# Per-tile loading of the last token group in the opening phase, with its squares and scales moved earlier

A Trainium2 kernel in raw Bass, reviewed for correctness before it was run.

## The reference

~~~python
import functools
import jax, jax.numpy as jnp
from jax import lax
import numpy as np
D_MODEL = 1024
BATCH = 1
SEQ = 128
DEPTH = 2
DEC_BATCH = 1
DEC_SEQ = 1024
PAST_LEN = 256
GRID_W = 64
N_EVEN = (DEPTH + 1) // 2
N_ODD = DEPTH // 2
MOD_CHUNKS = 6
EPS = 1e-6
CONV_DIM = D_MODEL // 2
CONV_W = 3
N_Q_HEADS = 8
N_KV_HEADS = 2
GQA_GROUP = N_Q_HEADS // N_KV_HEADS
HEAD_DIM = (D_MODEL // 2) // N_Q_HEADS
WINDOW = 128
ATTN_BLOCK = 128
ROPE_BASE = 10000.0
AB_IN = 3 * CONV_DIM + (N_Q_HEADS + 2 * N_KV_HEADS) * HEAD_DIM
AB_OUT = CONV_DIM + N_Q_HEADS * HEAD_DIM
GLA_HEADS = 4
GLA_DK = (D_MODEL // 2) // GLA_HEADS
GLA_DV = D_MODEL // GLA_HEADS
GLA_RANK = 16
GLA_GATE_NORM = 16.0
GLA_CHUNK = 64
GLA_IN = 2 * GLA_HEADS * GLA_DK + 2 * GLA_HEADS * GLA_DV + 2 * GLA_RANK
D_FF = 4 * D_MODEL
NEG_INF = -1e30
kernel_name = 'hybrid_diffusion_conv_swa_gla_step'
def rms_norm(x, g):
    xf = x.astype(jnp.float32)
    y = xf * lax.rsqrt(jnp.mean(xf * xf, axis=-1, keepdims=True) + EPS)
    return (y * g.astype(jnp.float32)).astype(x.dtype)
def modulation(cond, w, b):
    m = jax.nn.silu(cond) @ w + b
    return [t[:, None, :] for t in jnp.split(m, MOD_CHUNKS, axis=-1)]
def sq_relu_mlp(h, w1, w2):
    return jnp.square(jax.nn.relu(h @ w1)) @ w2
def adaln_layer(x, cond, mod_w, mod_b, norm_g, w1, w2, mixer):
    sh1, sc1, gt1, sh2, sc2, gt2 = modulation(cond, mod_w, mod_b)
    h = rms_norm(x, norm_g[0]) * (1 + sc1) + sh1
    mix, aux = mixer(h)
    x = x + gt1 * rms_norm(mix, norm_g[1])
    h = rms_norm(x, norm_g[2]) * (1 + sc2) + sh2
    x = x + gt2 * rms_norm(sq_relu_mlp(h, w1, w2), norm_g[3])
    return x, aux
def short_conv(u, w):
    n = u.shape[1]
    pad = CONV_W // 2
    up = jnp.pad(u, ((0, 0), (pad, pad), (0, 0)))
    out = up[:, 0:n] * w[0]
    for i in range(1, CONV_W):
        out = out + up[:, i:i + n] * w[i]
    return out
def axial_rope(x):
    n = x.shape[1]
    rows = n // GRID_W
    pos_r = jnp.repeat(jnp.arange(rows), GRID_W)
    pos_c = jnp.tile(jnp.arange(GRID_W), rows)
    half = HEAD_DIM // 2
    quarter = half // 2
    inv = ROPE_BASE ** (-(jnp.arange(quarter, dtype=jnp.float32) * 2.0 / half))
    def rot(xa, pos):
        ang = pos.astype(jnp.float32)[:, None] * inv[None, :]
        cos = jnp.cos(ang)[None, :, None, :].astype(x.dtype)
        sin = jnp.sin(ang)[None, :, None, :].astype(x.dtype)
        x1, x2 = xa[..., :quarter], xa[..., quarter:]
        return jnp.concatenate([x1 * cos - x2 * sin, x2 * cos + x1 * sin], axis=-1)
    return jnp.concatenate([rot(x[..., :half], pos_r), rot(x[..., half:], pos_c)], axis=-1)
def sink_softmax(logits, sink):
    sb = jnp.broadcast_to(sink[:, :, None, None], logits.shape[:-1] + (1,))
    p = jax.nn.softmax(jnp.concatenate([logits, sb], axis=-1), axis=-1)
    return p[..., :-1]
def ctx_attention(q, k, v, sink):
    b, s = q.shape[:2]
    nb = s // ATTN_BLOCK
    scale = HEAD_DIM ** -0.5
    qb = q.reshape(b, nb, ATTN_BLOCK, N_KV_HEADS, GQA_GROUP, HEAD_DIM).swapaxes(0, 1)
    sink_f = sink.astype(jnp.float32).reshape(N_KV_HEADS, GQA_GROUP)
    def one_block(qblk):
        sc = jnp.einsum('bqhgd,bkhd->bhgqk', qblk, k, preferred_element_type=jnp.float32) * scale
        p = sink_softmax(sc, sink_f).astype(v.dtype)
        return jnp.einsum('bhgqk,bkhd->bqhgd', p, v)
    o = lax.map(one_block, qb)
    return o.swapaxes(0, 1).reshape(b, s, N_Q_HEADS * HEAD_DIM)
def latent_attention(q, k, v, k_ctx, v_ctx, sink):
    b, n = q.shape[:2]
    nb = n // ATTN_BLOCK
    scale = HEAD_DIM ** -0.5
    qb = q.reshape(b, nb, ATTN_BLOCK, N_KV_HEADS, GQA_GROUP, HEAD_DIM)
    def bands(t):
        tp = jnp.pad(t, ((0, 0), (ATTN_BLOCK, ATTN_BLOCK), (0, 0), (0, 0)))
        tp = tp.reshape(b, nb + 2, ATTN_BLOCK, N_KV_HEADS, HEAD_DIM)
        return jnp.concatenate([tp[:, :-2], tp[:, 1:-1], tp[:, 2:]], axis=2)
    kb, vb = bands(k), bands(v)
    blk = jnp.arange(nb)[:, None, None]
    qi = jnp.arange(ATTN_BLOCK)[None, :, None]
    kj = jnp.arange(3 * ATTN_BLOCK)[None, None, :]
    qpos = blk * ATTN_BLOCK + qi
    kpos = (blk - 1) * ATTN_BLOCK + kj
    valid = (jnp.abs(kpos - qpos) <= WINDOW) & (kpos >= 0) & (kpos < n)
    s_loc = jnp.einsum('bnqhgd,bnkhd->bnhgqk', qb, kb, preferred_element_type=jnp.float32) * scale
    s_loc = jnp.where(valid[None, :, None, None], s_loc, NEG_INF)
    s_ctx = jnp.einsum('bnqhgd,bphd->bnhgqp', qb, k_ctx, preferred_element_type=jnp.float32) * scale
    sink_f = sink.astype(jnp.float32).reshape(N_KV_HEADS, GQA_GROUP)
    p = sink_softmax(jnp.concatenate([s_loc, s_ctx], axis=-1), sink_f).astype(v.dtype)
    n_loc = 3 * ATTN_BLOCK
    o = (jnp.einsum('bnhgqk,bnkhd->bnqhgd', p[..., :n_loc], vb)
         + jnp.einsum('bnhgqp,bphd->bnqhgd', p[..., n_loc:], v_ctx))
    return o.reshape(b, n, N_Q_HEADS * HEAD_DIM)
def ab_split(h, w_in, conv_w):
    b, n, _ = h.shape
    z = h @ w_in
    c = CONV_DIM
    qd = N_Q_HEADS * HEAD_DIM
    kd = N_KV_HEADS * HEAD_DIM
    gate_b, gate_c, xin = z[..., :c], z[..., c:2 * c], z[..., 2 * c:3 * c]
    o = 3 * c
    q = z[..., o:o + qd].reshape(b, n, N_Q_HEADS, HEAD_DIM)
    k = z[..., o + qd:o + qd + kd].reshape(b, n, N_KV_HEADS, HEAD_DIM)
    v = z[..., o + qd + kd:].reshape(b, n, N_KV_HEADS, HEAD_DIM)
    conv_out = gate_b * short_conv(gate_c * xin, conv_w)
    return conv_out, q, k, v
def ab_context_mixer(h, w_in, conv_w, sink, w_out):
    conv_out, q, k, v = ab_split(h, w_in, conv_w)
    attn = ctx_attention(q, k, v, sink)
    return jnp.concatenate([conv_out, attn], axis=-1) @ w_out, (k, v)
def ab_latent_mixer(h, k_ctx, v_ctx, w_in, conv_w, sink, w_out):
    conv_out, q, k, v = ab_split(h, w_in, conv_w)
    attn = latent_attention(axial_rope(q), axial_rope(k), v, k_ctx.astype(v.dtype), v_ctx.astype(v.dtype), sink)
    return jnp.concatenate([conv_out, attn], axis=-1) @ w_out, None
def gla_split(h, w_in, gate_w, gate_b):
    b, n, _ = h.shape
    z = h @ w_in
    qk = GLA_HEADS * GLA_DK
    vd = GLA_HEADS * GLA_DV
    q = z[..., :qk]
    k = z[..., qk:2 * qk]
    v = z[..., 2 * qk:2 * qk + vd]
    og = z[..., 2 * qk + vd:2 * qk + 2 * vd]
    rf = z[..., 2 * qk + 2 * vd:2 * qk + 2 * vd + GLA_RANK]
    rb = z[..., 2 * qk + 2 * vd + GLA_RANK:]
    def heads(t, d):
        return t.reshape(b, n, GLA_HEADS, d).transpose(0, 2, 1, 3)
    def log_gate(r, i):
        return jax.nn.log_sigmoid((r @ gate_w[i] + gate_b[i]).astype(jnp.float32)) / GLA_GATE_NORM
    return (heads(q, GLA_DK) * GLA_DK ** -0.5, heads(k, GLA_DK), heads(v, GLA_DV), og,
            heads(log_gate(rf, 0), GLA_DK), heads(log_gate(rb, 1), GLA_DK))
def gla_chunk_scan(q, k, v, g, s0):
    b, hh, n, _ = q.shape
    nc = n // GLA_CHUNK
    def chunks(t):
        return t.astype(jnp.float32).reshape(b, hh, nc, GLA_CHUNK, t.shape[-1]).transpose(2, 0, 1, 3, 4)
    causal = jnp.tril(jnp.ones((GLA_CHUNK, GLA_CHUNK), dtype=bool))[:, :, None]
    def step(S, inp):
        qc, kc, vc, gc = inp
        bc = jnp.cumsum(gc, axis=2)
        o = jnp.einsum('bhcd,bhde->bhce', qc * jnp.exp(bc), S)
        diff = bc[:, :, :, None, :] - bc[:, :, None, :, :]
        decay = jnp.exp(jnp.where(causal, diff, -jnp.inf))
        att = jnp.einsum('bhid,bhijd->bhij', qc, decay * kc[:, :, None, :, :])
        o = o + jnp.einsum('bhij,bhje->bhie', att, vc)
        bl = bc[:, :, -1:, :]
        S = (jnp.exp(bl[:, :, 0, :])[..., None] * S
             + jnp.einsum('bhcd,bhce->bhde', kc * jnp.exp(bl - bc), vc))
        return S, o
    S, o = lax.scan(step, s0.astype(jnp.float32), (chunks(q), chunks(k), chunks(v), chunks(g)))
    return o.transpose(1, 2, 0, 3, 4).reshape(b, hh, n, GLA_DV), S
def gla_mixer(q, k, v, og, gf, gb, s0f, s0b, norm_g, w_out):
    b, _, n, _ = q.shape
    of, sf = gla_chunk_scan(q, k, v, gf, s0f)
    rev = lambda t: jnp.flip(t, axis=2)
    ob, sb = gla_chunk_scan(rev(q), rev(k), rev(v), rev(gb), s0b)
    o = (of + rev(ob)).transpose(0, 2, 1, 3)
    o = rms_norm(o, norm_g).reshape(b, n, GLA_HEADS * GLA_DV).astype(og.dtype) * jax.nn.silu(og)
    return o @ w_out, sf, sb
def gla_context_mixer(h, w_in, gate_w, gate_b, norm_g, w_out):
    q, k, v, og, gf, gb = gla_split(h, w_in, gate_w, gate_b)
    s0 = jnp.zeros((h.shape[0], GLA_HEADS, GLA_DK, GLA_DV), jnp.float32)
    out, sf, sb = gla_mixer(q, k, v, og, gf, gb, s0, s0, norm_g, w_out)
    return out, (sf, sb)
def gla_latent_mixer(h, s0f, s0b, w_in, gate_w, gate_b, norm_g, w_out):
    q, k, v, og, gf, gb = gla_split(h, w_in, gate_w, gate_b)
    out, _, _ = gla_mixer(q, k, v, og, gf, gb, s0f, s0b, norm_g, w_out)
    return out, None
def setup_inputs(seed: int = 0) -> dict:
    key = jax.random.key(seed)
    ks = jax.random.split(key, 24)
    f32 = jnp.float32
    def nrm(k, shape, s):
        return jax.random.normal(k, shape, f32) * s
    return {
        'x_prompt': nrm(ks[0], (BATCH, SEQ, D_MODEL), 1.0),
        'x_sample': nrm(ks[1], (DEC_BATCH, DEC_SEQ, D_MODEL), 1.0),
        'cache_k': nrm(ks[2], (DEC_BATCH, N_EVEN, PAST_LEN, N_KV_HEADS, HEAD_DIM), 1.0),
        'cache_v': nrm(ks[3], (DEC_BATCH, N_EVEN, PAST_LEN, N_KV_HEADS, HEAD_DIM), 1.0),
        'state_fwd': nrm(ks[4], (DEC_BATCH, N_ODD, GLA_HEADS, GLA_DK, GLA_DV), 0.5),
        'state_bwd': nrm(ks[5], (DEC_BATCH, N_ODD, GLA_HEADS, GLA_DK, GLA_DV), 0.5),
        'c': nrm(ks[6], (DEC_BATCH, D_MODEL), 1.0),
        'c_ctx': nrm(ks[7], (D_MODEL,), 1.0),
        'mod_w': nrm(ks[8], (DEPTH, D_MODEL, MOD_CHUNKS * D_MODEL), D_MODEL ** -0.5),
        'mod_b': nrm(ks[9], (DEPTH, MOD_CHUNKS * D_MODEL), 0.02),
        'norm_g': 1.0 + nrm(ks[10], (DEPTH, 4, D_MODEL), 0.05),
        'ab_w_in': nrm(ks[11], (N_EVEN, D_MODEL, AB_IN), D_MODEL ** -0.5),
        'conv_w': nrm(ks[12], (N_EVEN, CONV_W, CONV_DIM), CONV_W ** -0.5),
        'attn_sink': nrm(ks[13], (N_EVEN, N_Q_HEADS), 1.0),
        'ab_w_out': nrm(ks[14], (N_EVEN, AB_OUT, D_MODEL), AB_OUT ** -0.5),
        'gla_w_in': nrm(ks[15], (N_ODD, D_MODEL, GLA_IN), D_MODEL ** -0.5),
        'gla_gate_w': nrm(ks[16], (N_ODD, 2, GLA_RANK, GLA_HEADS * GLA_DK), GLA_RANK ** -0.5),
        'gla_gate_b': nrm(ks[17], (N_ODD, 2, GLA_HEADS * GLA_DK), 0.1),
        'gla_norm_g': 1.0 + nrm(ks[18], (N_ODD, GLA_DV), 0.05),
        'gla_w_out': nrm(ks[19], (N_ODD, GLA_HEADS * GLA_DV, D_MODEL), (GLA_HEADS * GLA_DV) ** -0.5),
        'mlp_w1': nrm(ks[20], (DEPTH, D_MODEL, D_FF), D_MODEL ** -0.5),
        'mlp_w2': nrm(ks[21], (DEPTH, D_FF, D_MODEL), D_FF ** -0.5),
    }
def reference(x_prompt, x_sample, cache_k, cache_v, state_fwd, state_bwd, c, c_ctx,
              mod_w, mod_b, norm_g, ab_w_in, conv_w, attn_sink, ab_w_out,
              gla_w_in, gla_gate_w, gla_gate_b, gla_norm_g, gla_w_out, mlp_w1, mlp_w2):
    x = x_prompt
    cond_ctx = c_ctx[None, :]
    ks, vs, sfs, sbs = [], [], [], []
    for l in range(DEPTH):
        j = l // 2
        if l % 2 == 0:
            mixer = functools.partial(ab_context_mixer, w_in=ab_w_in[j], conv_w=conv_w[j],
                                      sink=attn_sink[j], w_out=ab_w_out[j])
        else:
            mixer = functools.partial(gla_context_mixer, w_in=gla_w_in[j], gate_w=gla_gate_w[j],
                                      gate_b=gla_gate_b[j], norm_g=gla_norm_g[j], w_out=gla_w_out[j])
        x, aux = adaln_layer(x, cond_ctx, mod_w[l], mod_b[l], norm_g[l], mlp_w1[l], mlp_w2[l], mixer)
        if l % 2 == 0:
            ks.append(aux[0])
            vs.append(aux[1])
        else:
            sfs.append(aux[0])
            sbs.append(aux[1])
    y_prompt = x
    new_cache_k = jnp.stack(ks, axis=1)
    new_cache_v = jnp.stack(vs, axis=1)
    new_state_fwd = jnp.stack(sfs, axis=1)
    new_state_bwd = jnp.stack(sbs, axis=1)
    x = x_sample
    for l in range(DEPTH):
        j = l // 2
        if l % 2 == 0:
            mixer = functools.partial(ab_latent_mixer, k_ctx=cache_k[:, j], v_ctx=cache_v[:, j],
                                      w_in=ab_w_in[j], conv_w=conv_w[j], sink=attn_sink[j], w_out=ab_w_out[j])
        else:
            mixer = functools.partial(gla_latent_mixer, s0f=state_fwd[:, j], s0b=state_bwd[:, j],
                                      w_in=gla_w_in[j], gate_w=gla_gate_w[j], gate_b=gla_gate_b[j],
                                      norm_g=gla_norm_g[j], w_out=gla_w_out[j])
        x, _ = adaln_layer(x, c, mod_w[l], mod_b[l], norm_g[l], mlp_w1[l], mlp_w2[l], mixer)
    y_sample = x
    return (y_prompt, y_sample, new_cache_k, new_cache_v, new_state_fwd, new_state_bwd)
_drawn_inputs = setup_inputs
def setup_inputs(seed=0):
    import zlib
    import numpy as np
    out = dict(_drawn_inputs(seed))
    spreads = {}
    factors = {'cache_k': 3.552,
     'cache_v': 3.131,
     'state_fwd': 25.86,
     'state_bwd': 29.274,
     'attn_sink': 8.0,
     'gla_norm_g': 8.595}
    for name, (base, spread) in spreads.items():
        noise = np.random.default_rng([zlib.crc32(name.encode()), seed]).standard_normal(out[name].shape)
        drawn = base * np.exp(spread * noise) if base else spread * noise
        out[name] = __import__('jax').numpy.asarray(drawn.astype(out[name].dtype))
    for name, factor in factors.items():
        out[name] = (out[name] * factor).astype(out[name].dtype)
    return out
~~~

## The kernel before

This version passed the check below.

Parts that the change does not touch are left out, as marked.

~~~python
from contextlib import ExitStack, contextmanager
import numpy as np
import concourse.bass as bass
from concourse import mybir
ALU = mybir.AluOpType
ACT = mybir.ActivationFunctionType
F32 = mybir.dt.float32
F32R = mybir.dt.float32r
U8 = mybir.dt.uint8
AX_X = mybir.AxisListType.X
P = 128
D = 1024
DC = D // P
TILES = 9
TOK = TILES * P
GROUPS = 3
GT = TILES // GROUPS
GN = GT * P
LAT = TOK - P
EPS = 1e-6
KINDS = 6
CONV = D // 2
CC = CONV // P
HD = 64
PAST = 256
FF = 4 * D
NF = FF // P
AB_IN = 2304
GH = 4
DV = 256
RANK = 16
ZR = 2 * RANK
GLA_IN = 3104
GATE_NORM = 16.0
LEVELS = [64, 32, 16, 8, 4, 2, 1]
SLOTS = 4
UNIT_BANKS = 2
MODS = 5
MOD_ROWS = 32
PARTS = 6
PIECES_HELD = 2 * SLOTS
PRODUCTS = 7
JOBS = FF // (2 * P)
BAND = 1e30
# ... lines 45 to 70 left out
def build(nc, io):
    base = 16512
    Q = TILES * D * 4
    RA, RB, RC, RD = (base + i * Q for i in range(4))
    RW = base + 4 * Q
    PANEL = D * 4
    RS = RW + 3 * SLOTS * PANEL
    RK = RS + 9248
    def at(name, shape, dt, offset):
        return nc.alloc_sbuf_tensor_at(name, shape, dt, offset=offset)
    x_in = at("x_in", [P, TILES, D], F32, RB)
    mod_w = [[at(f"mod_w{x}{i}", [P, 2, CONV], F32, (RA, RC)[i // 4] + 18432 * x + 4096 * (i % 4)) for i in range(DC)]
             for x in range(2)]
# ... lines 84 to 128 left out
    HG = DC * GN * 4
    TAIL = 2 * HG
# ... lines 131 to 141 left out
    HALF = 6144
# ... lines 143 to 218 left out
    with ExitStack() as ctx:
        ps = ctx.enter_context(nc.psum_tensor("ps", [P, 8, 512], F32))
        psf = ps[:, :, :].rearrange("p b n -> p (b n)")
        def sem(name):
            return ctx.enter_context(nc.semaphore(name))
        const_in = sem("const_in")
        landed = [sem(f"landed{i}") for i in range(DC + MODS)]
        mod_landed = landed[0:DC]
        modp_landed = landed[DC:DC + MODS]
        hid_out, HID_BASE = landed[0:4], 32
# ... lines 229 to 245 left out
        kc_read = sem("kc_read")
        first_in = [sem(f"first_in{i}") for i in range(GROUPS)]
        mod_rows = sem("mod_rows")
        dve_set = sem("dve_set")
# ... lines 250 to 330 left out
        diag_ready = sem("diag_ready")
        khn_t = sem("khn_t")
        khn_ready = sem("khn_ready")
        ob_ready = sem("ob_ready")
        ob_taken = sem("ob_taken")
        upd_ready = sem("upd_ready")
        st_ready = sem("st_ready")
        st_in = sem("st_in")
        stf_in = sem("stf_in")
        st_out = sem("st_out")
        o_ready = sem("o_ready")
        o_sum = sem("o_sum")
        o_sq = sem("o_sq")
        o_rcp = sem("o_rcp")
        o_gate = sem("o_gate")
        o_nrm = sem("o_nrm")
        ot_ready = sem("ot_ready")
        gm_hi = sem("gm_hi")
        gm_lo = sem("gm_lo")
        dec_ready = sem("dec_ready")
        gla_free = sem("gla_free")
        y_scaled = sem("y_scaled")
        pool_sum = sem("pool_sum")
        ek_ready = sem("ek_ready")
        k0_ready = sem("k0_ready")
        block = ctx.enter_context(nc.Block())
        N_CONST = 6
        O_BANK, TURN_BANK, ROWS_BANK, ROPE_BANK, KC_BANK = 3, 3, 2, 7, 5
        ROUNDS = 2 * KINDS - 2
        LATE = ROUNDS * DC
        IN_PANELS = 2 + 4 + 3 * CC
        UNITS = IN_PANELS * GROUPS
        CONV_UNIT = 6 * GROUPS
        PAIRS = 4 * TILES
        FIRST_USED = 2 * DC
        FRONT = ([(g, c) for half in range(2) for g in range(2) for c in range(CC * half, CC * (half + 1))]
                 + [(2, c) for c in range(DC)])
        second_landed = [(first_in[0], 32), (first_in[1], 16), (cond_in, 48), (const_in, 16 * N_CONST)]
        second_landed += [(mod_landed[b], 16) for b in range(DC - len(second_landed))]
        TURN_RING = (5, 6, 7, 3)
        RING = len(TURN_RING)
        TURN_MODS, COND_BANK = 4, 4
        PIECES = 2 * GROUPS
        MIXED = [(g, part) for g in range(GROUPS) for part in (1, 0)]
        MIX_CHUNKS = tuple(range(CC, DC)) + tuple(range(CC))
        OUT_SLOTS = ((0, 1, 2), (3, 0, 1), (2, 0, 1))
        OUT_ORDER = ((0, 1, 2), (1, 2, 0), (1, 2, 0))
        OUT_USES = [sum(s.count(i) for s in OUT_SLOTS) for i in range(GT + 1)]
        TURNS = [0] + list(range(TILES - 1, 0, -1))
        NL = len(LEVELS)
        WIDE = 2
        FINE = NL - WIDE
        def updates_done(n):
            return n if n < TILES else TILES - 1 + 2 * (n - TILES + 1)
        def own_tiles(b):
            return [0] if b == 0 else [x for x in (b - 1, b, b + 1) if 1 <= x < TILES]
        def pair_of_unit(u):
            return u - CONV_UNIT if u >= CONV_UNIT else None
        def pair_width(p):
            b = p // 4
            return (len(own_tiles(b)) + (2 if b else 0)) * P
        def s_bank(u):
            return psf[:, (4 + 2 * u) * 512:(6 + 2 * u) * 512]
        def weights(p):
            return (prob_0, prT_0) if p < 4 else (prob, prT)
        def wide(x):
            return x[:, :, :].rearrange("p t n -> p (t n)")
        mod_unit = [u for u in range(2, CONV_UNIT) for _ in range(2)]
        for s in range(UNITS - CONV_UNIT):
            late_burst = s // 3 % 3 == 2
            last = s >= UNITS - CONV_UNIT - 3
            mod_unit += [CONV_UNIT + s] * ((2, 2, 0) if last else (0, 2, 2) if late_burst else (2, 1, 1))[s % 3]
        assert len(mod_unit) == LATE
        def mods_after(u):
            return [k for k in range(LATE) if mod_unit[k] == u]
# ... lines 406 to 430 left out
        TURNED = ((1, (0,), (1,)), (1, (2,), (3,)), (1, (4,), (5, 6)), (1, (7,), ()), (2, (), (0, 1)), (2, (2,), (3, 4)),
                  (2, (5,), (6,)), (2, (7,), ()))
        Z_FIRST = 12
# ... lines 434 to 438 left out
        OP_PANELS = GROUPS * DC
        FEEDS_TO_GLA = IN_PANELS + OP_PANELS + 2 * NF + 7 * JOBS // 2 + 9 + 2 * OP_PANELS
        FEEDS_TO_PAIRS = [IN_PANELS + OP_PANELS + 2 * NF, FEEDS_TO_GLA + OP_PANELS + 2 * NF]
        PASSES = (0, JOBS, 2 * JOBS, 5 * JOBS // 2, 3 * JOBS)
        HELD = 7 * JOBS // 2
        MLP_USES = 6
        ACC_AFTER_GLA_IN = OUT_USES[GT - 1] + MLP_USES + 2 * GROUPS
# ... lines 446 to 452 left out
        POSTS = {(0, 3): 0, (3, 3): 1, (5, 3): 2}
# ... lines 454 to 459 left out
        SECOND = tuple(c + CC * k for c in range(CC) for k in range(2))
# ... lines 461 to 488 left out
        def _(sp):
            T = Tally()
# ... lines 491 to 496 left out
            def feed(pieces, slot=None):
# ... lines 498 to 501 left out
                sp.sem_inc(sp_gate, 1)
                for lo, up, c0, c1, src in pieces:
                    landed_in[s] += 16
                    dst = p_raw[s][lo:up, c0:c1] if c1 == DC else p_raw[s][lo:up, :, c0:c1]
                    sp.dma_start(dst, src).then_inc(pan_in[s], 16)
            def out_rows(layer, c):
                if layer:
                    src = io["gla_w_out"][0][P * c:P * (c + 1), :]
                elif c < CC:
                    src = io["ab_w_out"][0][P * c:P * (c + 1), :]
                else:
                    for u in range(2):
                        r = CONV + 4 * HD * u + HD * (c - CC)
                        yield HD * u, HD * (u + 1), 0, DC, io["ab_w_out"][0][r:r + HD, :].rearrange("p (c n) -> p c n", n=P)
                    return
                yield 0, P, 0, DC, src.rearrange("p (c n) -> p c n", n=P)
            def columns(w, f):
                return w.rearrange("(k p) (f n) -> f p k n", p=P, n=P)[f]
            def in_panel(p):
                w_in = io["ab_w_in"][0]
                if p < 2:
                    feed([(0, P, 0, DC, columns(w_in[:, 4 * CONV:4 * CONV + 2 * P], p))], p % 3)
                elif p < 6:
                    qw = w_in[:, 3 * CONV:4 * CONV].rearrange("(k p) (u j n) -> u j p k n", p=P, u=2, n=HD)
                    feed([(0, P, HD * u, HD * (u + 1), qw[u, p - 2]) for u in range(2)], p % 3)
                else:
                    i, part = divmod(p - 6, 3)
                    part = (1, 2, 0)[part]
                    feed([(0, P, 0, DC, columns(w_in[:, part * CONV:(part + 1) * CONV], i))], p % 3)
            def late_mod(k):
                if k >= MODS:
                    sp.wait_ge(modp_used, FIRST_USED + k - MODS + 1)
                layer, kind = divmod(k // DC + 2, KINDS)
                b = k % DC
                src = io["mod_w"][layer][P * b:P * (b + 1), kind * D:(kind + 1) * D]
                sp.dma_start(mod_p[k % MODS][:], src).then_inc(modp_landed[k % MODS], 16)
            def first_mod(half, b):
                src = io["mod_w"][0][P * b:P * (b + 1), 0:2 * D].rearrange("p (a h n) -> p a h n", a=2, h=2)
                if half:
                    sp.wait_ge(*second_landed[b])
                    sp.dma_start(mod_w[1][b][:], src[:, :, 1, :]).then_inc(second_landed[b][0], 16)
                else:
                    sp.dma_start(mod_w[0][b][:], src[:, :, 0, :]).then_inc(mod_landed[b], 16)
            def first_x(n):
                if n == 0:
                    sp.dma_start(x_in[:, 0, :], io["x_prompt"][0]).then_inc(first_in[0], 16)
                    sp.dma_start(x_in[:, 1:3, :], io["x_sample"][0, 0:2 * P].rearrange("(t p) d -> p t d", p=P)).then_inc(
                        first_in[0], 16)
                else:
                    sp.dma_start(x_in[:, 3 * n:3 * n + 3, :], io["x_sample"][0, GN * n - P:GN * (n + 1) - P].rearrange(
                        "(t p) d -> p t d", p=P)).then_inc(first_in[n], 16)
            first_x(0)
            first_x(1)
            for b in range(DC):
                first_mod(0, b)
            in_panel(0)
            for b in range(DC):
                first_mod(1, b)
            first_x(2)
            in_panel(1)
            for k in range(MODS):
                late_mod(k)
            for dst, src in ((cosT[:], io["c_cos"]), (sinT[:], io["c_sin"]), (rot[:], io["c_rot"])):
                sp.dma_start(dst, src).then_inc(rope_in, 16)
            for dst, src in ((kc_n[:], io["cache_k"][0, 0].rearrange("(t p) h d -> p t (h d)", p=P)),
                             (v_c[:], io["cache_v"][0, 0].rearrange("(t p) h d -> p t (h d)", p=P)),
                             (band[:, 0, :], io["c_band"][:, 0, :]), (band[:, 2, :], io["c_band"][:, 1, :])):
                sp.dma_start(dst, src).then_inc(att_in, 16)
            for u in range(UNITS):
                if u % GROUPS == 0 and u // GROUPS + 2 < IN_PANELS:
                    in_panel(u // GROUPS + 2)
                for k in mods_after(u):
                    if k + MODS < LATE:
                        late_mod(k + MODS)
            for p in range(3):
                feed(out_rows(0, out_chunk(0, p)))
            sp.wait_ge(modp_used, FIRST_USED + LATE)
            sp.sem_inc(pan_used, 1)
            feed(out_rows(0, out_chunk(0, 3)))
            def load_x(layer, n):
                if layer == 0:
                    if n == 0:
                        sp.dma_start(xt[0][:, 0, :], io["x_prompt"][0]).then_inc(x_loaded[0], 16)
                        sp.dma_start(xt[0][:, 1:3, :], io["x_sample"][0, 0:2 * P].rearrange("(t p) d -> p t d", p=P)).then_inc(
                            x_loaded[0], 16)
                    else:
                        sp.dma_start(xt[0][:, 3 * n:3 * n + 3, :], io["x_sample"][0, GN * n - P:GN * (n + 1) - P].rearrange(
                            "(t p) d -> p t d", p=P)).then_inc(x_loaded[n], 16)
                else:
# ... lines 591 to 600 left out
            def mlp_panels(layer):
# ... lines 602 to 636 left out
                def rows_in(n):
# ... lines 638 to 641 left out
                    if kind == 0:
                        sp.dma_start(p_raw[s][:], w2[2 * j]).then_inc(pan_in[s], 16)
                    elif kind == 1:
                        sp.dma_start(p_raw[s][:, CC:DC], w2[2 * j + 1][:, CC:DC]).then_inc(pan_in[s], 16)
                    else:
# ... lines 647 to 732 left out
        FACTORS = len(factor_at)
# ... lines 734 to 750 left out
        E_BANK = (2, 7)
# ... lines 752 to 791 left out
        def _(pool):
            T = Tally()
# ... lines 794 to 820 left out
        @block.scalar
        def _(act):
            T = Tally()
            def small(dst, src):
                act.dma_start(dst, src).then_inc(const_in, 16)
            small(rows1[0:96, :], io["mod_b"].rearrange("l (r n) -> (l r) n", n=P))
            small(rows2[0:64, :], io["norm_g"].rearrange("l i (r n) -> (l i r) n", n=P))
            small(rows2[64:72, :], io["gla_gate_b"].rearrange("a d (r n) -> (a d r) n", n=P))
            small(rows2[72:74, :], io["gla_norm_g"].rearrange("a (r n) -> (a r) n", n=P))
            small(rows2[74:86, :], io["conv_w"].rearrange("a w (r n) -> (a w r) n", n=P))
            small(sink[:], io["attn_sink"].partition_broadcast(P).rearrange("p a h -> p (a h)"))
            def own(ins):
                ins.then_inc(act_own, 1)
                act.wait_ge(act_own, T.next(act_own))
            act.wait_ge(dve_set, 3)
            act.wait_ge(cond_turned, 1)
            nc.scalar.activation(csil[:, :, 0:2], ps[:, COND_BANK, 0:16].rearrange("p (c k) -> p k c", c=2),
                                 ACT.Silu).then_inc(csil_ready, 1)
            turned = [0]
            def turn_take(bank, g, layer, kind, c, hi=None):
                act.wait_ge(tr_done, T.next(tr_done))
                n = turned[0]
                turned[0] += 1
                if n >= 2:
                    act.wait_ge(h_ready, n - 1)
                for out in ([h32[n % 2][:]] if hi is None else [h32[n % 2][:], hi]):
                    for lo, up, cond in conds(g):
                        last = nc.scalar.activation(out[:, lo * P:up * P], ps[:, bank, lo * P:up * P], ACT.Identity,
                                                    bias=mods[:, layer, kind, c, cond:cond + 1],
                                                    scale=mods[:, layer, kind + 1, c, cond:cond + 1])
                last.then_inc(tr_read, 1)
            def panel_split_hi(s, pieces=1, width=P):
                act.wait_ge(pan_in[s], T.next(pan_in[s], 16 * pieces))
                nc.scalar.activation(p_hi[s][:, :, 0:width], p_raw[s][:, :, 0:width], ACT.Copy).then_inc(pan_hi, 1)
            def first_square(g, tiles=range(GT)):
                for t in tiles:
                    i = GT * g + t
                    if t == 0:
                        act.wait_ge(first_in[g], 32 if g == 0 else 16)
                    own(nc.scalar.activation(junk_n[:], x_in[:, i, :], ACT.Square, scale=1.0 / 32,
                                             accum_out=st_n[:, 1, 3, 0, i:i + 1]))
                    nc.scalar.activation(st_n[:, 1, 3, 1, i:i + 1], st_n[:, 1, 3, 0, i:i + 1], ACT.Sqrt,
                                         bias=eps[:, 0:1]).then_inc(pre_root, 1)
            def late_rows(q):
                act.wait_ge(modp_used, FIRST_USED + DC * (q + 1))
                if q:
                    act.wait_ge(mod_turned, 2 + q)
                nc.scalar.activation(mod_r[:], ps[:, ROWS_BANK, 0:256], ACT.Copy).then_inc(mod_rows, 1)
            def unit_take(u):
                p, n = divmod(u, GROUPS)
                b = u % UNIT_BANKS
                cols = slice(GN * n, GN * (n + 1))
                src = ps[:, b, 0:GN]
                act.wait_ge(unit_done, u + 1)
                if p < 6:
                    dst = k_t[:, cols] if p == 0 else v_t[:, cols] if p == 1 else q_t[:, p - 2, cols]
                    nc.scalar.activation(dst, src, ACT.Copy, scale=1.0 if p < 2 else HD ** -0.5).then_inc(unit_read, 1)
                    return
                i, part = divmod(p - 6, 3)
                if part == 1:
                    if i:
                        act.wait_ge(conv_y, i)
                    else:
                        act.wait_ge(u_clear, 1)
                    if n == 0:
                        nc.scalar.activation(u_cv[:, 1:P + 1], ps[:, b, 0:P], ACT.Copy)
                        nc.scalar.activation(u_cv[:, P + 3:GN + 3], ps[:, b, P:GN], ACT.Copy).then_inc(unit_read, 1)
                    else:
                        nc.scalar.activation(u_cv[:, GN * n + 3:GN * (n + 1) + 3], src, ACT.Copy).then_inc(unit_read, 1)
                    return
                if part == 2:
                    act.wait_ge(conv_u, GROUPS * i + n + 1)
                elif i:
                    act.wait_ge(conv_m, GROUPS * (i - 1) + n + 1)
                nc.scalar.activation(c_cv[:, cols], src, ACT.Copy).then_inc(unit_read, 1)
            def mod_sums(half):
                act.wait_ge(modp_used, DC * (half + 1))
                cols = slice(256 * half, 256 * (half + 1))
                nc.scalar.activation(mod_a[:, cols], ps[:, ROWS_BANK, cols], ACT.Copy).then_inc(mod_rows, 1)
            def first_take(n):
                g, c = FRONT[n]
                turn_take(TURN_RING[n % RING], g, 0, 0, c, h0[g][0][:, c, :] if act_makes_hi(g, c) else None)
            first_square(0)
            first_square(1)
            mod_sums(0)
            panel_split_hi(0)
            act.wait_ge(mods_ready, 1)
            for n in range(DC):
                first_take(n)
            mod_sums(1)
            act.wait_ge(mods_ready, 2)
            for n in range(DC, 2 * DC):
                first_take(n)
                if DC < n < DC + 4:
                    first_square(2, (n - DC - 1,))
            panel_split_hi(1)
            unit_take(0)
            for n in range(2 * DC, 3 * DC):
                first_take(n)
                if n == 2 * DC + RING - 1:
                    unit_take(1)
            def exps(p):
                x = smx[:, p % 2]
                out, n = weights(p)[0], pair_width(p)
                for u in range(2):
                    act.wait_ge(s_max, 2 * p + u + 1)
                    nc.scalar.activation(wide(out[u])[:, 0:n], s_bank(u)[:, 0:n], ACT.Exp, bias=x[:, 1, u:u + 1],
                                         accum_out=x[:, 2, u:u + 1])
                    head = p % 4 + 4 * u
                    nc.scalar.activation(x[:, 3, u:u + 1], sink[:, head:head + 1], ACT.Exp,
                                         bias=x[:, 1, u:u + 1]).then_inc(s_exp, 1)
            def turned_weights(p):
                n = pair_width(p)
                for u in range(2):
                    act.wait_ge(pt_ready, 2 * p + u + 1)
                    last = nc.scalar.activation(wide(weights(p)[1][u])[:, 0:n], s_bank(u)[:, 0:n], ACT.Copy)
                last.then_inc(pt_a, 1)
            def output_take(p):
                b, j = divmod(p, 4)
                act.wait_ge(pv_ready, p + 1)
                nc.scalar.activation(q_t[:, j, b * P:(b + 1) * P], ps[:, O_BANK, 2 * P:3 * P], ACT.Copy).then_inc(ao_taken, 1)
            def mixed_hi(i):
                g, part = MIXED[i]
                cols = slice(GN * g, GN * (g + 1))
                if part == 0:
                    act.wait_ge(conv_m, GROUPS * (CC - 1) + g + 1)
                    act.wait_ge(cache_out, 32)
                    nc.scalar.activation(conv_hi[:, :, cols], conv_f[:, :, cols], ACT.Copy).then_inc(mix_hi, 1)
                else:
                    if g:
                        act.wait_ge(ao_taken, PAIRS)
                    nc.scalar.activation(at_hi[g][:], q_t[:, :, cols], ACT.Copy).then_inc(mix_hi, 1)
# ... lines 953 to 1000 left out
            def pre_square(layer, part, g):
                for t in range(GT):
                    i = 3 * g + t
                    if part:
                        act.wait_ge(x_new, T.next(x_new))
                    elif t == 0:
                        act.wait_ge(x_new, T.next(x_new, GT))
                    own(nc.scalar.activation(junk_n[:], xt[layer][:, i, :], ACT.Square, scale=1.0 / 32,
# ... lines 1009 to 1128 left out
            def pairs(layer):
# ... lines 1130 to 1135 left out
                for j in range(JOBS):
                    for step in range(PRODUCTS):
# ... lines 1138 to 1147 left out
                        if j + 1 < JOBS:
                            round_piece(layer, j + 1, step)
                        elif step in (4, 6):
                            round_held(layer, step // 2 - 2)
                        if (j, step) == (0, 5):
# ... lines 1153 to 1298 left out
            def exp_factor(kind, tile, level=0):
# ... lines 1300 to 1306 left out
                if kind in ("k1", "q0"):
                    nc.scalar.activation(out, (bc_b if kind == "k1" else bc_f)[:, tile], ACT.Exp, scale=s).then_inc(e_ready, 1)
                elif kind == "q1":
                    r = gap_at[(kind, tile, 0)]
                    act.wait_ge(d_ready, r + 1)
# ... lines 1312 to 1421 left out
        def _(dve):
            T = Tally()
            V = nc.vector
# ... lines 1425 to 1432 left out
            def split_lo(s, width=P):
                dve.wait_ge(pan_hi, T.next(pan_hi))
                V.tensor_tensor(p_lo[s][:, :, 0:width], p_raw[s][:, :, 0:width], p_hi[s][:, :, 0:width].bitcast(F32),
                                ALU.subtract).then_inc(pan_lo, 1)
            def first_scale(g, tiles=range(GT)):
                for t in tiles:
                    i = GT * g + t
                    r = st_n[:, 1, 3, 2, i:i + 1]
                    dve.wait_ge(pre_root, T.next(pre_root))
                    own(V.reciprocal(r, st_n[:, 1, 3, 1, i:i + 1]))
                    V.tensor_scalar(x_in[:, i, :], x_in[:, i, :], r, None, ALU.mult).then_inc(xn_ready, 1)
            turned = [0]
            def turn_split(h, c, hi_made=False):
                n = turned[0]
                turned[0] += 1
                dve.wait_ge(tr_read, T.next(tr_read))
                if not hi_made:
                    own(V.tensor_scalar(h[0][:, c, :], h32[n % 2][:], 1.0, None, ALU.mult))
                V.tensor_tensor(h[1][:, c, :], h32[n % 2][:], h[0][:, c, :].bitcast(F32), ALU.subtract).then_inc(h_ready, 1)
            first_scale(0)
            first_scale(1)
            dve.wait_ge(vec_turned, 1)
            V.tensor_copy(vec1[:, 0:96], ps[:, 7, 0:96]).then_inc(vec_copied, 1)
            V.tensor_copy(vec2[:, 0:86], ps[:, 7, P:P + 86]).then_inc(vec_copied, 1)
            dve.wait_ge(vec_copied, 2)
            for layer in range(2):
                bias = vec1[:, 48 * layer:48 * (layer + 1)].rearrange("p (a c) -> p a c", c=DC).unsqueeze(3)
                last = V.tensor_copy(mods[:, layer], bias.broadcast_to([P, KINDS, DC, 2]))
            own(last)
            def weigh(layer, kind, norm, plus, c0=0, c1=DC):
                g = vec2[:, 32 * layer + 8 * norm + c0:32 * layer + 8 * norm + c1].unsqueeze(2).broadcast_to([P, c1 - c0, 2])
                x = mods[:, layer, kind, c0:c1]
                return V.scalar_tensor_tensor(out=x, in0=x, scalar=plus, in1=g, op0=ALU.add, op1=ALU.mult)
            def first_add(half):
                dve.wait_ge(mod_turned, half + 1)
                for kind in range(2):
                    m = mods[:, 0, kind, CC * half:CC * (half + 1)].rearrange("p (j i) k -> p j i k", i=2)
                    x = ps[:, TURN_MODS, 256 * half:256 * (half + 1)].rearrange("p (i j r) -> p j i r", i=2, j=4)
                    last = V.tensor_tensor(m, x[:, 2 * kind:2 * kind + 2, :, 0:2], m, ALU.add)
                own(last)
                weigh(0, 1, 0, 1.0, CC * half, CC * (half + 1)).then_inc(mods_ready, 1)
            def first_split(n):
                g, c = FRONT[n]
                turn_split(h0[g], c, act_makes_hi(g, c))
            first_add(0)
            split_lo(0)
            for n in range(DC):
                first_split(n)
            first_add(1)
            for n in range(DC, 3 * DC):
                first_split(n)
                if DC + 1 < n < DC + 5:
                    first_scale(2, (n - DC - 2,))
                if n == 2 * DC - 1:
                    split_lo(1)
            dve.wait_ge(h_ready, GROUPS * DC)
            V.memset(u_cv[:], 0.0).then_inc(u_clear, 1)
            dve.wait_ge(u_clear, 1)
            def late_add(q):
                dve.wait_ge(mod_turned, q + 3)
                x = ps[:, TURN_BANK, 0:256].rearrange("p (i j r) -> p j i r", i=2, j=4)[:, :, :, 0:2]
                layer, kind = divmod(q + 2, KINDS)
                m = mods[:, layer, kind].rearrange("p (j i) k -> p j i k", i=2)
                V.tensor_tensor(m, x, m, ALU.add).then_inc(mod_added, 1)
            def rope(r):
                x, cols = rope_piece(r)
                if r == 0:
                    dve.wait_ge(rope_in, 48)
                dve.wait_ge(rope_mm, r + 1)
                V.tensor_tensor(rt2[:], ps[:, ROPE_BANK, :], sinT[:, cols], ALU.mult).then_inc(rope_read, 1)
                own(V.tensor_tensor(x, x, cosT[:, cols], ALU.mult))
                dve.wait_ge(rope_read, r + 1)
                V.tensor_tensor(x, x, rt2[:], ALU.add).then_inc(rope_done, 1)
                dve.wait_ge(rope_done, r + 1)
            def conv(u):
                i, part, n = (u - CONV_UNIT) // 9, (u - CONV_UNIT) // 3 % 3, u % GROUPS
                cols = slice(GN * n, GN * (n + 1))
                w = [vec2[:, 74 + CC * a + i:75 + CC * a + i] for a in range(3)]
                if part == 1:
                    for v in (u, u - GROUPS):
                        dve.wait_ge(*reads(v))
                    for d0, s0, m in ([(1, 0, P), (P + 3, P, GN - P)] if n == 0 else [(GN * n + 3, GN * n, GN)]):
                        last = V.tensor_tensor(u_cv[:, d0:d0 + m], u_cv[:, d0:d0 + m], c_cv[:, s0:s0 + m], ALU.mult)
                    last.then_inc(conv_u, 1)
                    if n == 2:
                        dve.wait_ge(conv_u, GROUPS * (i + 1))
                        own(V.tensor_scalar(y_cv[:], u_cv[:, 0:1154], w[0], None, ALU.mult))
                        own(V.scalar_tensor_tensor(out=y_cv[:], in0=u_cv[:, 1:1155], scalar=w[1], in1=y_cv[:],
                                                   op0=ALU.mult, op1=ALU.add))
                        V.scalar_tensor_tensor(out=y_cv[:], in0=u_cv[:, 2:1156], scalar=w[2], in1=y_cv[:],
# ... lines 1523 to 1722 left out
            def sum_weights(layer, j, i):
# ... lines 1724 to 1729 left out
                if i == 0:
                    dve.wait_ge(w_in[j % 2], W_BASE + 16 * (JOBS // 2 * layer + j // 2 + 1))
                elif i == 1:
                    dve.wait_ge(w_summed, n + 1)
                out, x, y, op = ((w_sum[0][:], w_block(j, 1, 0), w_block(j, 1, 1), ALU.add),
# ... lines 1735 to 1799 left out
            LEFT, RIGHT = slice(0, D // 2), slice(D // 2, D)
            def pass_read(layer, kind, t):
# ... lines 1802 to 1804 left out
                if kind == 1:
                    last = V.tensor_tensor(xn[:, t, :], pp[layer][:, t, :], x, ALU.add)
                elif kind == 2:
                    last = V.tensor_tensor(xn[:, t, LEFT], xn[:, t, LEFT], x[:, RIGHT], ALU.add)
                elif kind == 3:
                    V.tensor_tensor(xn[:, t, LEFT], xn[:, t, LEFT], x[:, LEFT], ALU.add)
                    last = V.tensor_tensor(xn[:, t, RIGHT], u_sum[:, t, :], x[:, LEFT], ALU.add)
# ... lines 1812 to 1819 left out
            def pairs(layer):
# ... lines 1821 to 1829 left out
                for j in range(JOBS):
                    for step in range(PRODUCTS):
# ... lines 1832 to 1842 left out
                        if j + 1 < JOBS:
# ... lines 1844 to 1848 left out
                            split_piece(layer, j + 1, step)
                        elif step in (3, 5):
                            sum_held(layer, step // 2 - 1)
                            split_rows(layer, step // 2 - 1)
# ... lines 1853 to 1971 left out
            def scale(kind, tile, level=0):
# ... lines 1973 to 1975 left out
                if kind in ("S", "M"):
# ... lines 1977 to 1980 left out
                    out, x = xx[level % 2][0 if kind == "S" else 1][:], (gk if kind == "S" else gq)[:, tile]
                elif kind == "k1":
                    if a:
                        dve.wait_ge(khn_t, a)
                    out, x = kh[:], gk[:, tile]
                elif kind == "q1":
                    if a > 1:
                        dve.wait_ge(ob_ready, a)
# ... lines 1989 to 2016 left out
            for a, tile in enumerate(TURNS):
                for level in range(NL):
# ... lines 2019 to 2021 left out
                    if level > WIDE:
                        place(a, level - 1)
                    elif level == 0 and a:
                        place(a - 1, NL - 1)
                    if level == 1 and a:
# ... lines 2027 to 2108 left out
        def _(pe):
            T = Tally()
            M = nc.tensor
# ... lines 2112 to 2117 left out
            def first_turn(g, c):
# ... lines 2119 to 2124 left out
                for t in range(GT):
                    last = turn(ps[:, b, t * P:(t + 1) * P], x_in[:, GT * g + t, c * P:(c + 1) * P])
                last.then_inc(tr_done, 1)
            late = [0]
# ... lines 2129 to 2223 left out
            def first_mod(half, b):
# ... lines 2225 to 2227 left out
                else:
                    pe.wait_ge(mod_landed[b], 16)
                for j in range(4):
                    last = M.matmul(ps[32 * j:32 * j + MOD_ROWS, ROWS_BANK, 256 * half:256 * (half + 1)], csil[:, b, :],
# ... lines 2232 to 2261 left out
            for u in range(UNITS):
# ... lines 2263 to 2265 left out
                if pair:
                    unit(u, lambda c: output(pair - 1) if c == 3 else None)
                elif u >= GROUPS:
                    unit(u)
                if u == 2:
# ... lines 2271 to 2405 left out
            def pair_products(layer, j):
                n = JOBS * layer + j
                before = JOBS * layer + j - 2
                for step in range(PRODUCTS):
                    pe.wait_ge(piece_lo, PRODUCTS * n + step + 1)
                    which = (0, 1, 2, 1, 0, 1, 2)[step]
                    if step < 3:
                        if j == 0:
                            pe.wait_ge(*((up_read[0], T.last(up_read[0]) + 1), (up_read[1], T.last(up_read[1]) + 1),
                                         (acc_read[0], acc_uses[0]))[which])
                        elif j == 1:
                            pe.wait_ge(*((acc_read[0], acc_uses[0]), (acc_read[1], acc_uses[1]), (acc_read[1], acc_uses[1]))[which])
                        else:
                            pe.wait_ge(*((c_relu, 4 * before + 1), (c_summed, 5 * before + 4), (c_summed, 5 * before + 5))[which])
                    elif step == 4:
                        pe.wait_ge(p1_copied, n + 1)
                    else:
# ... lines 2423 to 2604 left out
            def gram(a, i, stationary, moving):
                if i == 0 and a:
                    pe.wait_ge(gram_taken, FINE * a - 1)
                elif i == 3 and a:
                    pe.wait_ge(gram_taken, FINE * a)
                elif i == 4:
                    pe.wait_ge(diag_ready, a + 1)
                elif i > 4:
                    pe.wait_ge(gram_taken, FINE * a + i - 2 - WIDE)
                for h in range(GH):
                    x, y = stationary[:, h, :], moving[:, h, :]
                    if i == 0:
                        out = ps[:, 0, h * P:(h + 1) * P]
                        M.matmul(out, x, y, start=True, stop=False)
                        last = M.matmul(out, x, y, start=False, stop=True)
                    elif i <= WIDE:
                        n = LEVELS[i - 1]
                        for b in range(P // n):
# ... lines 2623 to 2732 left out
_INS = ["x_prompt", "x_sample", "cache_k", "cache_v", "state_fwd", "state_bwd", "c", "c_ctx", "mod_w", "mod_b", "norm_g",
        "ab_w_in", "conv_w", "attn_sink", "ab_w_out", "gla_w_in", "gla_gate_w", "gla_gate_b", "gla_norm_g", "gla_w_out",
        "mlp_w1", "mlp_w2"]
_OUTS = [("y_prompt", (1, P, D)), ("y_sample", (1, LAT, D)), ("new_cache_k", (1, 1, P, 2, HD)),
         ("new_cache_v", (1, 1, P, 2, HD)), ("new_state_fwd", (1, 1, GH, P, DV)), ("new_state_bwd", (1, 1, GH, P, DV))]
def kernel(**inputs):
# ... lines 2739 to 2743 left out
    io = {name: nc.dram_tensor(name, a.shape, mybir.dt.from_np(a.dtype), kind="ExternalInput").ap()
          for name, a in arrays.items()}
    for name, shape in _OUTS:
        io[name] = nc.dram_tensor(name, shape, F32, kind="ExternalOutput").ap()
    for name in ("x_scratch", "og_scratch"):
        io[name] = nc.dram_tensor(name, (TILES, P, D), F32, kind="Internal").ap()
    io["hid_scratch"] = nc.dram_tensor("hid_scratch", (JOBS, PRODUCTS, P, GN), F32, kind="Internal").ap()
# ... lines 2751 to 2754 left out
~~~

## The change

The last group of three token tiles used to arrive as one DMA, so its normalization could start only when all three tiles were in. The change loads the group tile by tile, each tile with its own (semaphore, base) pair in `last_in`, reusing the landing semaphores of the early modulation panels. ScalarE can then square the first tile before it waits for the second half of the modulation, and VectorE scales the first two tiles at matching earlier points among the turned chunks.

~~~diff
--- before.py
+++ after.py
@@ -364,8 +364,9 @@
         PAIRS = 4 * TILES
         FIRST_USED = 2 * DC
         FRONT = ([(g, c) for half in range(2) for g in range(2) for c in range(CC * half, CC * (half + 1))]
                  + [(2, c) for c in range(DC)])
+        last_in = [(first_in[2], 0), (mod_landed[0], 16), (mod_landed[1], 16)]
         second_landed = [(first_in[0], 32), (first_in[1], 16), (cond_in, 48), (const_in, 16 * N_CONST)]
         second_landed += [(mod_landed[b], 16) for b in range(DC - len(second_landed))]
         TURN_RING = (5, 6, 7, 3)
         RING = len(TURN_RING)
@@ -546,11 +547,17 @@
                 if n == 0:
                     sp.dma_start(x_in[:, 0, :], io["x_prompt"][0]).then_inc(first_in[0], 16)
                     sp.dma_start(x_in[:, 1:3, :], io["x_sample"][0, 0:2 * P].rearrange("(t p) d -> p t d", p=P)).then_inc(
                         first_in[0], 16)
+                elif n == 1:
+                    sp.dma_start(x_in[:, 3:6, :], io["x_sample"][0, 2 * P:5 * P].rearrange("(t p) d -> p t d", p=P)).then_inc(
+                        first_in[1], 16)
                 else:
-                    sp.dma_start(x_in[:, 3 * n:3 * n + 3, :], io["x_sample"][0, GN * n - P:GN * (n + 1) - P].rearrange(
-                        "(t p) d -> p t d", p=P)).then_inc(first_in[n], 16)
+                    for t in range(GT):
+                        if t:
+                            sp.wait_ge(*last_in[t])
+                        src = io["x_sample"][0, (GT * n - 1 + t) * P:(GT * n + t) * P]
+                        sp.dma_start(x_in[:, GT * n + t, :], src).then_inc(last_in[t][0], 16)
             first_x(0)
             first_x(1)
             for b in range(DC):
                 first_mod(0, b)
@@ -854,9 +861,11 @@
                 nc.scalar.activation(p_hi[s][:, :, 0:width], p_raw[s][:, :, 0:width], ACT.Copy).then_inc(pan_hi, 1)
             def first_square(g, tiles=range(GT)):
                 for t in tiles:
                     i = GT * g + t
-                    if t == 0:
+                    if g == 2:
+                        act.wait_ge(last_in[t][0], last_in[t][1] + 16)
+                    elif t == 0:
                         act.wait_ge(first_in[g], 32 if g == 0 else 16)
                     own(nc.scalar.activation(junk_n[:], x_in[:, i, :], ACT.Square, scale=1.0 / 32,
                                              accum_out=st_n[:, 1, 3, 0, i:i + 1]))
                     nc.scalar.activation(st_n[:, 1, 3, 1, i:i + 1], st_n[:, 1, 3, 0, i:i + 1], ACT.Sqrt,
@@ -907,13 +916,14 @@
             act.wait_ge(mods_ready, 1)
             for n in range(DC):
                 first_take(n)
             mod_sums(1)
+            first_square(2, (0,))
             act.wait_ge(mods_ready, 2)
             for n in range(DC, 2 * DC):
                 first_take(n)
-                if DC < n < DC + 4:
-                    first_square(2, (n - DC - 1,))
+                if n in (DC + 1, DC + 3):
+                    first_square(2, ((n - DC + 1) // 2,))
             panel_split_hi(1)
             unit_take(0)
             for n in range(2 * DC, 3 * DC):
                 first_take(n)
@@ -1480,10 +1490,10 @@
                 first_split(n)
             first_add(1)
             for n in range(DC, 3 * DC):
                 first_split(n)
-                if DC + 1 < n < DC + 5:
-                    first_scale(2, (n - DC - 2,))
+                if n in (DC, DC + 2, DC + 4):
+                    first_scale(2, ((n - DC) // 2,))
                 if n == 2 * DC - 1:
                     split_lo(1)
             dve.wait_ge(h_ready, GROUPS * DC)
             V.memset(u_cv[:], 0.0).then_inc(u_clear, 1)
~~~

## The check

The check is the build for the chip, then a run in the instruction-level simulator with its race detector on. The run must end, and the outputs must be finite and agree with the reference within bounds. The ways it can end:

A. it passes
B. a data race: two accesses to the same memory (SBUF, PSUM or DRAM) that nothing orders, a PSUM bank conflict among them
C. a semaphore race: a wait that different increments can meet, or an increment or clear that is not ordered with a wait and can change what the wait sees
D. deadlock or hang: instructions wait on each other for ever, whether the build finds the cycle, the simulator stops, or the run times out
E. NaN or inf turns up in an output or on the way
F. wrong values: finite, but they differ from the reference by more than the check allows
G. a read of memory that was never written or still holds another tile's data, or an access out of bounds
H. the build refuses the kernel: no space, an operand or instruction that the hardware rules do not allow, or a check of the builder such as low-precision accumulation
I. the chip stops the program with an error

## The review, before the run

**Semaphores of the three tile loads (least trusted place).** `last_in = [(first_in[2], 0), (mod_landed[0], 16), (mod_landed[1], 16)]` says that `mod_landed[0]` and `mod_landed[1]` stand at 16 when the tile DMAs use them. The next lines of the file say otherwise.

`second_landed` starts with four entries, and `DC - len(second_landed)` is 8 - 4 = 4. The appended entries are therefore `(mod_landed[0], 16)` to `(mod_landed[3], 16)`, for b = 4..7. `first_mod(1, 4)` waits for `mod_landed[0] >= 16` and then adds 16 to it. `first_mod(1, 5)` does the same on `mod_landed[1]`.

The SP order is `first_x(0)`, `first_x(1)`, `first_mod(0, b)`, `in_panel(0)`, `first_mod(1, b)`, `first_x(2)`. The increments on `mod_landed[0]` are:
- `first_mod(0, 0)`: 0 to 16.
- `first_mod(1, 4)`: +16, issued after a wait for 16.
- tile 7 of `x_in`: +16, issued after `sp.wait_ge(*last_in[1])`, which is again a wait for 16.

That last wait was already met before `first_mod(1, 4)` was issued, so it orders nothing. The panel DMA and the tile 7 DMA can be in flight together on one semaphore, which ends at 48. `mod_landed[1]` has the same trouble with `first_mod(1, 5)` and tile 8.

ScalarE waits `act.wait_ge(last_in[t][0], last_in[t][1] + 16)`, that is 32. The panel alone, the tile alone, or a mix of their per-engine increments can meet it. The PE wait for panel 4 of the second half is partly elided. By the `second_landed` scheme it is also 32, and tile 7 can help satisfy it.

The Trainium skill's "DMA: Bandwidth & Descriptors" page describes this case. Two DMAs in flight on one semaphore can satisfy a wait before the intended one has landed, and the page's advice is one semaphore per slot in flight.

The data consequence is that the square of `x_in[:, 7, :]` or `x_in[:, 8, :]` may read before the load lands. `mods_ready >= 2` does not close this: it proves that the modulation sums are done, not that the x tiles arrived.

**Later use of the same semaphores.** `hid_out, HID_BASE = landed[0:4], 32` assumes that these four semaphores leave the opening phase at 32. Two of them now leave at 48, and the diff does not change `HID_BASE`. Waits counted from that base on `landed[0]` and `landed[1]` can pass one DMA early. This comes later than the first fault.

**First tile.** Tile 6 uses `first_in[2]` from 0 to 16 and ScalarE waits for 16. It is the only DMA seen on that semaphore, so it is safe.

**Source slices.** For n = 2, rows `(5 + t) * P : (6 + t) * P` cover 640 to 1024, as before. For n = 1, `2 * P : 5 * P` equals 256 to 640, as before. Destinations are tiles 6, 7 and 8. Safe.

**Order of squares and scales.** ScalarE squares tile 6 before take 8, tile 7 after take 9 and tile 8 after take 11. VectorE scales them after splits 8, 10 and 12. The index expressions give 1, 2 and 0, 1, 2. `pre_root` is still produced and consumed in tile order, with nine of each.

**Deadlock.** Take n waits for `h_ready >= n - 1`, so take 9 needs splits only up to 7 and take 11 up to 9. The scale of tile 7 comes after split 10 and that of tile 8 after split 12, so neither blocks the square it waits for. The square of tile 6 waits only for its DMA, whose SP predecessors do not depend on ScalarE's new position. No cycle.

**Buffers and numerics.** `junk_n` is still guarded by `own`, and the `st_n` columns are separate per tile. The arithmetic is unchanged. No PSUM bank gets a new use.

The doubt left is how the race detector names the fault. The same missing order could appear as a DMA write against the ScalarE read of `x_in`, but the ambiguous wait at 32 is the direct form.

A 3%, B 15%, C 76%, D 1%, E 1%, F 1%, G 2%, H 0.5%, I 0.5%.

Forecast: C

## The result

The version failed with a semaphore race.

~~~text
SemaphoreRace: PE (I-13738) waits for semaphore $101 landed0 >= 32, which can be met by SP (I-397) (incremented it to 32) and also by SP (I-406) (incremented it to 48): on hardware the wait may pass after either.
~~~

## The repair

A later version passed the same check. Against the failing version:

~~~diff
--- before.py
+++ after.py
@@ -359,19 +359,19 @@
         ROUNDS = 2 * KINDS - 2
         LATE = ROUNDS * DC
         IN_PANELS = 2 + 4 + 3 * CC
         UNITS = IN_PANELS * GROUPS
         CONV_UNIT = 6 * GROUPS
         PAIRS = 4 * TILES
         FIRST_USED = 2 * DC
         FRONT = ([(g, c) for half in range(2) for g in range(2) for c in range(CC * half, CC * (half + 1))]
                  + [(2, c) for c in range(DC)])
-        last_in = [(first_in[2], 0), (mod_landed[0], 16), (mod_landed[1], 16)]
+        last_in = [(first_in[2], 0), (first_in[0], 48), (first_in[1], 32)]
         second_landed = [(first_in[0], 32), (first_in[1], 16), (cond_in, 48), (const_in, 16 * N_CONST)]
         second_landed += [(mod_landed[b], 16) for b in range(DC - len(second_landed))]
         TURN_RING = (5, 6, 7, 3)
         RING = len(TURN_RING)
         TURN_MODS, COND_BANK = 4, 4
         PIECES = 2 * GROUPS
         MIXED = [(g, part) for g in range(GROUPS) for part in (1, 0)]
         MIX_CHUNKS = tuple(range(CC, DC)) + tuple(range(CC))
         OUT_SLOTS = ((0, 1, 2), (3, 0, 1), (2, 0, 1))
~~~

## Why

`mod_landed = landed[0:DC]`, so `landed0` in the message is `mod_landed[0]`. The failing line is `last_in = [(first_in[2], 0), (mod_landed[0], 16), (mod_landed[1], 16)]`. It takes 16 as the value of the two borrowed semaphores when the tile loads use them.

That count leaves out one user. `second_landed` has four listed entries and appends `DC - len(second_landed)` = 4 more, `(mod_landed[0], 16)` to `(mod_landed[3], 16)`. So `first_mod(1, 4)` waits for `mod_landed[0] >= 16` and adds 16, and `first_mod(1, 5)` does the same on `mod_landed[1]`.

In SP order `mod_landed[0]` receives:
- 0 to 16 from `first_mod(0, 0)`;
- 16 to 32 from `first_mod(1, 4)`;
- 32 to 48 from the `t = 1` load of `first_x(2)`, tile 7.

The last is issued after `sp.wait_ge(*last_in[t])`, a wait for 16. That was already met before the second increment was issued, so nothing keeps the panel's DMA and the tile's DMA apart.

The two SP numbers in the message fit this. If each wait and each DMA takes one number and I-397 is the DMA of `first_mod(1, 4)`, then b = 5, 6, 7 take I-398 to I-403. Tile 6 takes I-404, the wait I-405 and tile 7 I-406.

By the `second_landed` scheme, PE waits for 32 to know that the second-half panel of b = 4 is in. Either DMA can raise the count from 16 to 32, so the wait does not tell which landed. That is the reported race. The line of the PE wait is among those left out; the message gives its value.

By the same arithmetic ScalarE's `act.wait_ge(last_in[t][0], last_in[t][1] + 16)` for tile 7 waits for 32, which the panel alone can meet. `mod_landed[1]` has the same pattern with tile 8. No run above shows whether these would be reported next; only the first finding is printed.

The repair changes one line, to `(first_in[0], 48)` and `(first_in[1], 32)`. `first_in[0]` reaches 32 from the two loads of `first_x(0)` and 48 from `first_mod(1, 0)`. Tile 7 now waits for 48 before it adds 16, and ScalarE waits for 64. `first_in[1]` reaches 16 from `first_x(1)` and 32 from `first_mod(1, 1)`. Tile 8 waits for 32, and ScalarE waits for 48.

Each SP wait now asks for everything issued earlier on that semaphore, as far as the printed lines show. The two loads of `first_x(0)` are still in flight together on `first_in[0]`, but the printed waits ask for both, at 32. After them at most one DMA at a time is in flight on each of these two semaphores, so each value waited for has one meaning. This is a cure, not a silencing: the loads are really ordered, and the later version passed the check.

The repair also leaves `mod_landed[0]` and `mod_landed[1]` at 32 after the opening loads, as far as the printed lines show, which is what `hid_out, HID_BASE = landed[0:4], 32` counts from. Keeping the two semaphores and correcting the base to 32 would order the tile loads, but would leave those semaphores at 48 against that base. That variant was not run, and the waits that use `HID_BASE` are left out.

The moved squares and scales, the source slices and the separate branch for `n == 1` are unchanged in the passing version. They have nothing to do with the fault.

## On a chip

It could do harm on a chip: the "DMA: Bandwidth & Descriptors" page of the Trainium skill says that two DMAs in flight on one semaphore can let a wait pass before the intended data has landed, and reports stale reads measured on trn2. Here PE could read an incomplete modulation panel, or ScalarE could square a tile of `x_in` that has not arrived. How often the timing would allow it is not shown.

## The review in hindsight

The forecast was right, and the deciding step was to expand `DC - len(second_landed)` to 4. That showed that `first_mod(1, 4)` and `first_mod(1, 5)` already use the two borrowed semaphores. Listing the three increments in SP order then gave 16, 32, 48; the last two are the values in the message.

The review also saw why the guard is empty: the wait for 16 "was already met before `first_mod(1, 4)` was issued, so it orders nothing".

It put ScalarE's wait first. The tool stopped on PE's wait for 32, which the review named as well ("By the `second_landed` scheme it is also 32, and tile 7 can help satisfy it"), although that line is left out. Its remark on `HID_BASE` was never tested by a run, but the repair leaves that base valid.

## What to carry to other kernels

When a change borrows a semaphore for one more DMA, list every increment on it in issue order, including those from tables built by a loop or a computed length. Where the issuer's wait is what keeps the new DMA apart from the earlier ones, it must ask for the full sum of all earlier increments; a wait for a smaller value that the same engine has already waited for adds no order. Then check every other wait on that semaphore, and any later base value that counts from its final total.
